# A change to a kernel

A Trainium2 kernel in Tile. Each change is traced through the code before it is run; then its result is given, and at the end why.

## The inputs

From the reference program:

~~~python
D_MODEL = 1024
BATCH = 1
SEQ = 2048
DEPTH = 1
MIX_WIDTH = D_MODEL
S5_WIDTH = D_MODEL // 4
S5_GROUP_DIM = 16
S5_GROUPS = S5_WIDTH // S5_GROUP_DIM
S5_STATE = 64
SSD_INNER = MIX_WIDTH - S5_WIDTH
SSD_HEAD_DIM = 64
SSD_HEADS = SSD_INNER // SSD_HEAD_DIM
SSD_GROUPS = 4
SSD_HPG = SSD_HEADS // SSD_GROUPS
SSD_STATE = 128
SSD_CONV = 4
SSD_CHUNK = 128
SSD_CONV_DIM = SSD_INNER + 2 * SSD_GROUPS * SSD_STATE
IN_COLS = S5_WIDTH + SSD_INNER + SSD_CONV_DIM + SSD_HEADS
MEM_LEN = 256
XA_HEADS = 4
XA_HEAD_DIM = D_MODEL // XA_HEADS
D_FF = 256 * ((8 * D_MODEL // 3 + 255) // 256)
FFN_CONV = 3
NORM_EPS = 1e-6
kernel_name = "hybrid_s5_ssd_xattn_convffn"
~~~

The reference program's inputs, by name, type and shape:

~~~text
x: float32 [1, 2048, 1024]
mem: float32 [1, 256, 1024]
mix_norm_w: float32 [1, 1024]
w_in: float32 [1, 1024, 2828]
s5_lambda_re: float32 [1, 16, 64]
s5_lambda_im: float32 [1, 16, 64]
s5_log_dt: float32 [1, 16]
s5_b_re: float32 [1, 16, 64, 16]
s5_b_im: float32 [1, 16, 64, 16]
s5_c_re: float32 [1, 16, 16, 64]
s5_c_im: float32 [1, 16, 16, 64]
s5_d: float32 [1, 256]
s5_w_glu: float32 [1, 256, 256]
ssd_conv_w: float32 [1, 4, 1792]
ssd_conv_b: float32 [1, 1792]
ssd_dt_bias: float32 [1, 12]
ssd_a_log: float32 [1, 12]
ssd_d: float32 [1, 12]
ssd_norm_w: float32 [1, 768]
w_out: float32 [1, 1024, 1024]
xa_norm_w: float32 [1, 1024]
mem_norm_w: float32 [1, 1024]
xa_wq: float32 [1, 1024, 1024]
xa_wk: float32 [1, 1024, 1024]
xa_wv: float32 [1, 1024, 1024]
xa_wo: float32 [1, 1024, 1024]
ffn_norm_w: float32 [1, 1024]
ffn_w_up: float32 [1, 1024, 5632]
ffn_conv_w: float32 [1, 3, 2816]
ffn_conv_b: float32 [1, 2816]
ffn_w_down: float32 [1, 2816, 1024]
final_norm_w: float32 [1024]
~~~

## The kernel

This version passes the check below. Parts that the changes do not touch are left out, as marked.

~~~python
from contextlib import ExitStack
import numpy as np
import concourse.bass as bass
import concourse.tile as tile
from concourse import mybir
from concourse.masks import make_identity
F32 = mybir.dt.float32
F32R = mybir.dt.float32r
I32 = mybir.dt.int32
AF = mybir.ActivationFunctionType
ALU = mybir.AluOpType
AX = mybir.AxisListType
P = 128
LOG2E = 1.4426950408889634
ROUND = 12582912.0
def flat(a):
    return a.rearrange("p a b -> p (a b)")
def bcol(a, n):
    return a.rearrange("p (a b) -> p a b", b=1).to_broadcast([a.shape[0], a.shape[1], n])
class Kit:
    def __init__(self, tc, cx, n_t, n_raw):
        self.tc, self.nc = tc, tc.nc
        self.V, self.S, self.G, self.TE = tc.nc.vector, tc.nc.scalar, tc.nc.gpsimd, tc.nc.tensor
        ep = cx.enter_context
        self.cp = ep(tc.tile_pool(name="const", bufs=1))
        self.dp = ep(tc.tile_pool(name="dram", bufs=1, space=bass.MemoryType.DRAM))
        self.rp = ep(tc.tile_pool(name="raw", bufs=n_raw))
        self.tp = ep(tc.tile_pool(name="t", bufs=n_t))
        self.pp = ep(tc.tile_pool(name="ps", bufs=8, space=bass.MemoryType.PSUM))
        self.sm = ep(tc.tile_pool(name="small", bufs=4))
        self.fg, self.bg = [], []
        nc = self.nc
        self.ident = self.cp.tile([P, P], F32, name="ident")
        make_identity(nc, self.ident)
        self.m05 = self.cp.tile([P, 1], F32, name="m05")
        nc.vector.memset(self.m05, -0.5)
    def raw(self, n=1024):
        return self.rp.tile([P, n], F32, tag="raw", name="raw")
    def t(self, dt=F32, n=512, p=P):
        return self.tp.tile([p, n], dt, tag="t", name="t")
    def ps(self):
        return self.pp.tile([P, 512], F32, tag="ps", name="ps")
    def step(self, n=1, m=1):
        for lst, k in ((self.fg, n), (self.bg, m)):
            for _ in range(k):
                while lst:
                    try:
                        next(lst[0])
                        break
                    except StopIteration:
                        lst.pop(0)
    def drain(self, bg=False):
        lst = self.bg if bg else self.fg
        while lst:
            try:
                next(lst[0])
            except StopIteration:
                lst.pop(0)
    def halves(self, src, hi, lo):
        self.S.activation(hi, src, AF.Copy)
        self.V.tensor_tensor(lo, src, hi.bitcast(F32), op=ALU.subtract)
    def split(self, src, n=512):
        hi, lo = self.t(F32R, n), self.t(F32R, n)
        self.halves(src, hi, lo)
        return hi, lo
    def split2(self, raw):
        return [self.split(raw[:, 0:512]), self.split(raw[:, 512:1024])]
    def load(self, src):
        raw = self.raw()
        self.nc.sync.dma_start(out=raw, in_=src)
        return raw
    def load2(self, src):
        return self.split2(self.load(src))
    def mm3(self, out, terms, first=True, last=True):
        n = len(terms)
        for i, (lh, ll, rh, rl) in enumerate(terms):
            self.TE.matmul(out, lh, rh, start=first and i == 0, stop=False)
            self.TE.matmul(out, lh, rl, start=False, stop=False)
            self.TE.matmul(out, ll, rh, start=False, stop=last and i == n - 1)
    def rstd(self, out, ss, scale, eps):
        n = out.shape[1]
        self.V.tensor_scalar(out, ss, scale, eps, op0=ALU.mult, op1=ALU.add)
        self.G.tensor_tensor(out, out, self.m05[:, 0:1].to_broadcast([P, n]), op=ALU.pow)
    def norm(self, x, xs, w):
        ss = self.sm.tile([P, 1], F32, tag="ss", name="ss")
        self.S.activation(xs, x, AF.Square, accum_out=ss)
        self.rstd(ss, ss, 1.0 / 1024, 1e-6)
        self.V.scalar_tensor_tensor(xs, x, ss[:, 0:1], w, op0=ALU.mult, op1=ALU.mult)
    def tr4(self, src, hf):
        p = self.ps()
        for q in range(4):
            c = (hf * 4 + q) * 128
            self.TE.transpose(p[:, q * 128:q * 128 + 128], src[:, c:c + 128], self.ident)
        return p
    def exp(self, pool, x, n, tag):
        V = self.V
        def t(nm, dt=F32):
            return pool.tile([P, n], dt, tag=f"{tag}{nm}", name=f"{tag}{nm}")
        r, kf, p, ki = t("r"), t("k"), t("p"), t("i", I32)
        V.tensor_scalar(r, x, -87.0, 88.0, op0=ALU.max, op1=ALU.min)
        V.tensor_scalar(kf, r, LOG2E, ROUND, op0=ALU.mult, op1=ALU.add)
        V.tensor_scalar(kf, kf, ROUND, None, op0=ALU.subtract)
# ... lines 103 to 105 left out
        V.tensor_tensor(p, p, r, op=ALU.mult)
        for c in (1 / 120., 1 / 24., 1 / 6., 0.5, 1.0):
            V.scalar_tensor_tensor(p, p, c, r, op0=ALU.add, op1=ALU.mult)
        V.tensor_scalar(kf, kf, 127.0, None, op0=ALU.add)
        V.tensor_copy(ki, kf)
        V.tensor_scalar(ki, ki, 23, None, op0=ALU.logical_shift_left)
        V.scalar_tensor_tensor(p, p, 1.0, ki.bitcast(F32), op0=ALU.add, op1=ALU.mult)
        return p
class MixerIn:
    def __init__(self, k, cx, a, dram, T):
        self.k, self.a, self.d, self.T, self.NB = k, a, dram, T, T // 512
        nc, tc, V, G = k.nc, k.tc, k.V, k.G
        ep = cx.enter_context
        def pool(nm, bufs):
# ... lines 120 to 125 stand in the diff
        self.cw = c([P, 14, 5], "cw")
        nc.sync.dma_start(out=self.cw, in_=a["ssd_cw"])
        V.tensor_scalar(self.cw, self.cw, 0.5, None, op0=ALU.mult)
        self.dtb = c([12, 1], "dtb")
        nc.sync.dma_start(out=self.dtb, in_=a["ssd_dtb"])
        self.D, self.nw = c([P, 6], "D"), c([P, 6], "nw")
        nc.sync.dma_start(out=self.D, in_=a["ssd_D"])
        nc.sync.dma_start(out=self.nw, in_=a["ssd_nw"])
        V.tensor_scalar(self.nw, self.nw, 0.5, None, op0=ALU.mult)
        al = c([P, 12], "al")
        G.dma_start(out=al, in_=a["ssd_alog"].partition_broadcast(P))
        self.na = c([P, 12], "na")
        V.tensor_scalar(self.na, k.exp(self.sp, al, 12, "ea"), -1.0, None, op0=ALU.mult)
        self.one = c([P, 1], "one")
        V.memset(self.one, 1.0)
        self.tri = c([P, P], "tri")
        V.memset(self.tri, 1.0)
        G.affine_select(out=self.tri, in_=self.tri, pattern=[[1, P]], compare_op=ALU.is_ge, fill=0.0, base=0, channel_multiplier=-1)
# ... lines 144 to 151 left out
        G.affine_select(out=self.last, in_=self.last, pattern=[[0, P]], compare_op=ALU.is_ge, fill=0.0, base=-127, channel_multiplier=1)
# ... lines 153 to 162 left out
        k.halves(wdr, self.wdh, self.wdl)
# ... lines 164 to 166 left out
        for q in self.pk:
            V.memset(q, 0.0)
        self.prev = [self.u() for i in range(2)]
        for q in self.prev:
            V.memset(q, 0.0)
    def u(self, n=384, dt=F32):
# ... lines 173 to 179 stand in the diff
    def norm1_direct(self):
        k = self.k
        hs = [(k.t(F32R), k.t(F32R)) for _ in range(8)]
        for t in range(4):
            xs = self.norm1(t)
            for hf in range(2):
                p = k.tr4(xs, hf)
                for q in range(4):
                    h, l = hs[hf * 4 + q]
                    s, pq = slice(t * 128, t * 128 + 128), p[:, q * 128:q * 128 + 128]
                    k.halves(pq, h[:, s], l[:, s])
        return hs
    def norm1_rest(self):
        k = self.k
        for t in range(4, self.T // 128):
            xs = self.norm1(t)
            yield
            yield
            ht = k.raw()
            for hf in range(2):
                k.S.activation(ht[:, hf * 512:hf * 512 + 512], k.tr4(xs, hf), AF.Copy)
# ... lines 201 to 211 stand in the diff
        self.fetch()
        p = k.ps()
        for part in range(2):
            h, l = w[part]
            k.mm3(p, [(h[:, q * 128:q * 128 + 128], l[:, q * 128:q * 128 + 128], *hs[part * 4 + q]) for q in range(4)], first=part == 0, last=part == 1)
            k.step()
        return p
    def fetch(self):
        if self.order:
            self.ahead.append(self.k.load2(self.a["w_in"][self.order.pop(0)]))
# ... lines 222 to 233 left out
        k.V.scalar_tensor_tensor(xc, th, 1.0, xc, op0=ALU.add, op1=ALU.mult)
        return xc
    def zgate(self, p, i):
# ... lines 237 to 239 left out
        z = self.zp.tile([P, 512], F32, tag=f"z{i}", name="z")
        k.V.scalar_tensor_tensor(z, th, 1.0, p, op0=ALU.add, op1=ALU.mult)
        return z
    def dtprep(self, hs, b):
        k, V, S, TE = self.k, self.k.V, self.k.S, self.k.TE
        p = k.ps()
        k.mm3(p[0:12, :], [(self.wdh[:, q * 12:q * 12 + 12], self.wdl[:, q * 12:q * 12 + 12], *hs[q]) for q in range(8)])
# ... lines 247 to 249 left out
        pt = k.ps()
        for c in range(4):
            TE.transpose(pt[:, c * 12:c * 12 + 12], df[:, c * 128:c * 128 + 128], k.ident[0:12, 0:12])
# ... lines 253 to 258 left out
        V.tensor_scalar(s, e, 2.0, None, op0=ALU.add)
        V.reciprocal(s, s)
        V.tensor_tensor(s, s, e, op=ALU.mult)
        V.tensor_tensor(s2, s, s, op=ALU.mult)
        V.tensor_scalar(q, s2, 1 / 15., 1 / 13., op0=ALU.mult, op1=ALU.add)
        V.tensor_tensor(q, q, s2, op=ALU.mult)
        for c in (1 / 11., 1 / 9., 1 / 7., 1 / 5., 1 / 3.):
            V.scalar_tensor_tensor(q, q, c, s2, op0=ALU.add, op1=ALU.mult)
        V.scalar_tensor_tensor(q, q, 1.0, s, op0=ALU.add, op1=ALU.mult)
        V.tensor_scalar(v, v, 0.0, None, op0=ALU.max)
        dt, da, acs, hr, nacs, E, cd = sm("dt"), sm("da"), sm("acs"), sm("hr", F32R), sm("nacs"), sm("E"), sm("cd")
        V.scalar_tensor_tensor(dt, q, 2.0, v, op0=ALU.mult, op1=ALU.add)
# ... lines 271 to 276 stand in the diff
        pk = self.pk[b % 2]
        V.tensor_copy(hr, acs)
        V.tensor_copy(pk[:, :, 0:12], r4(hr.bitcast(F32)))
        V.tensor_tensor(pk[:, :, 32:44], r4(acs), r4(hr.bitcast(F32)), op=ALU.subtract)
        yield
        pr = k.ps()
        for c in range(4):
            TE.transpose(pr[0:44, c * 128:c * 128 + 128], pk[:, c, :], k.ident)
        rows = k.t(F32R, p=44)
        S.activation(rows, pr[0:44, :], AF.Copy)
        V.tensor_scalar(nacs, acs, -1.0, None, op0=ALU.mult)
        S.activation(E, acs, AF.Exp)
        pc = k.ps()
        TE.matmul(pc[:, 0:48], self.last, acs, start=True, stop=True)
# ... lines 291 to 293 left out
    def ssd(self, b, pr, dd, xs, Bs, Cs, zs, sqacc):
        k, V, S, G, TE = self.k, self.k.V, self.k.S, self.k.G, self.k.TE
        r6 = lambda a: a.rearrange("p (a b) -> p a b", b=64)
        v6 = lambda a, c: bcol(a[:, c * 12 + pr * 6:c * 12 + pr * 6 + 6], 64)
        L = self.lp.tile([P, 4, 6, P], F32, tag="L", name="L")
        for hh in range(6):
            h = pr * 6 + hh
            p = k.ps()
            TE.matmul(p, self.sel[h], dd["rows"], start=True, stop=False)
# ... lines 303 to 309 stand in the diff
            cs = slice(c * 128, c * 128 + 128)
            px = k.ps()
            for i in range(3):
                TE.transpose(px[:, i * 128:i * 128 + 128], xs[i][:, cs], k.ident)
            xdt, xdd = self.u(), self.u()
            V.tensor_tensor(r6(xdt), r6(px[:, 0:384]), v6(dd["dt"], c), op=ALU.mult)
            V.tensor_tensor(r6(xdd), r6(xdt), L[:, c, :, 127:128].to_broadcast([P, 6, 64]), op=ALU.mult)
            pB = k.ps()
            for i in range(2):
                TE.transpose(pB[:, i * 128:i * 128 + 128], Bs[i][:, cs], k.ident)
            Bt = self.u(256)
            S.activation(Bt, pB[:, 0:256], AF.Copy)
            st[c] = [xdt, xdd, Bt]
        def stage_cb(c):
            cs = slice(c * 128, c * 128 + 128)
            pc = k.ps()
            for i in range(2):
                TE.matmul(pc[:, i * 128:i * 128 + 128], Bs[i][:, cs], Cs[i][:, cs], start=True, stop=True)
            M = [self.u() for _ in range(2)]
            for i in range(2):
                m3 = M[i].rearrange("p (h l) -> p h l", h=3)
                V.tensor_tensor(m3, L[:, c, i * 3:i * 3 + 3, :], pc[:, i * 128:i * 128 + 128].rearrange("p (h l) -> p h l", h=1).to_broadcast([P, 3, P]), op=ALU.mult)
            st[c].append(M)
        def stage_y(c):
            cs = slice(c * 128, c * 128 + 128)
            xdt, xdd, Bt, M = st[c]
            po = k.ps()
            for i in range(2):
                o = slice(i * 192, i * 192 + 192)
                TE.matmul(po[:, o], Cs[i][:, cs], self.prev[pr][:, o], start=True, stop=True)
            yo = self.u()
            V.tensor_tensor(r6(yo), r6(po[:, 0:384]), v6(dd["E"], c), op=ALU.mult)
            pS = k.ps()
            for i in range(2):
                o = slice(i * 192, i * 192 + 192)
                TE.matmul(pS[:, o], Bt[:, i * 128:i * 128 + 128], xdd[:, o], start=True, stop=True)
            np_ = self.u()
            V.tensor_tensor(r6(np_), r6(self.prev[pr]), v6(dd["cd"], c), op=ALU.mult)
            V.tensor_tensor(np_, pS[:, 0:384], np_, op=ALU.add)
            self.prev[pr] = np_
            pd = k.ps()
            for h in range(6):
                o = slice(h * 64, h * 64 + 64)
                TE.matmul(pd[:, o], M[h // 3][:, (h % 3) * 128:(h % 3) * 128 + 128], xdt[:, o], start=True, stop=True)
            V.tensor_tensor(yo, pd[:, 0:384], yo, op=ALU.add)
            st[c] = yo
        def stage_out(c):
            cs = slice(c * 128, c * 128 + 128)
            yo = st.pop(c)
            py = k.ps()
            for i in range(3):
                TE.transpose(py[:, i * 128:i * 128 + 128], yo[:, i * 128:i * 128 + 128], k.ident)
            for i in range(3):
                j = pr * 3 + i
                V.scalar_tensor_tensor(gt[i][:, cs], xs[i][:, cs], self.D[:, j:j + 1], py[:, i * 128:i * 128 + 128], op0=ALU.mult, op1=ALU.add)
                V.tensor_tensor(gt[i][:, cs], gt[i][:, cs], zs[j][:, cs], op=ALU.mult)
# ... lines 366 to 380 left out
        for i in range(3):
            j = pr * 3 + i
            if pr == 0 and i == 0:
                S.activation(sqacc, gt[i], AF.Square)
            else:
                sq = k.t()
                S.activation(sq, gt[i], AF.Square)
# ... lines 388 to 402 stand in the diff
        for pr in range(2):
            one += [2 + pr * 3 + i for i in range(3)] + [8 + pr * 3 + i for i in range(3)]
            for i in range(2):
                one += [14 + pr * 2 + i, 18 + pr * 2 + i]
        self.order, self.ahead = one * self.NB, []
        hs = self.norm1_direct()
        self.fetch()
        self.fetch()
# ... lines 411 to 418 stand in the diff
            for i in range(2):
                p = self.proj(hs, i)
                ut = k.t()
                k.S.activation(ut, p, AF.Copy)
                k.nc.scalar.dma_start(out=self.d["u"][i][:, b * 512:b * 512 + 512], in_=ut)
                next(dtp, None)
            for pr in range(2):
                if b == self.NB - 1 and pr == 1:
                    k.bg.append(last)
                for i in range(3):
                    zs[pr * 3 + i] = self.zgate(self.proj(hs, 2 + pr * 3 + i), pr * 3 + i)
                    next(dtp, None)
                xs = [self.conv(self.proj(hs, 8 + pr * 3 + i), pr * 3 + i) for i in range(3)]
# ... lines 432 to 437 stand in the diff
def s5_setup(k, a, d, up, NJ):
    nc, V, G, TE, S = k.nc, k.V, k.G, k.TE, k.S
    sp = d["s5p"]
    sm = lambda nm, dt=F32: sp.tile([P, 16], dt, tag="5" + nm, name=nm)
    def b16(x, n=16):
        return bcol(x, n)
# ... lines 444 to 446 left out
    G.dma_start(out=ld, in_=a["s5_ldt"].partition_broadcast(P))
# ... lines 448 to 454 left out
    x1, ph, kf = sm("x1"), sm("ph"), sm("kf")
    V.tensor_tensor(x1, lr, dt, op=ALU.mult)
    mag = k.exp(sp, x1, 16, "e2")
    V.tensor_tensor(ph, li, dt, op=ALU.mult)
    yield
    V.tensor_scalar(kf, ph, 0.6366197723675814, ROUND, op0=ALU.mult, op1=ALU.add)
    V.tensor_scalar(kf, kf, ROUND, None, op0=ALU.subtract)
# ... lines 462 to 465 left out
    V.tensor_scalar(k0, ki, 1, None, op0=ALU.bitwise_and)
    V.tensor_scalar(k1, ki, 2, None, op0=ALU.bitwise_and)
# ... lines 468 to 473 left out
    V.tensor_tensor(z, ph, ph, op=ALU.mult)
    V.tensor_scalar(s0, z, -1.9515295891e-4, 8.3321608736e-3, op0=ALU.mult, op1=ALU.add)
    V.tensor_tensor(s0, s0, z, op=ALU.mult)
    V.scalar_tensor_tensor(s0, s0, -1.6666654611e-1, z, op0=ALU.add, op1=ALU.mult)
    V.scalar_tensor_tensor(s0, s0, 1.0, ph, op0=ALU.add, op1=ALU.mult)
    V.tensor_scalar(c0, z, 2.443315711809948e-5, -1.388731625493765e-3, op0=ALU.mult, op1=ALU.add)
    V.tensor_tensor(c0, c0, z, op=ALU.mult)
    V.scalar_tensor_tensor(c0, c0, 4.166664568298827e-2, z, op0=ALU.add, op1=ALU.mult)
    V.scalar_tensor_tensor(c0, c0, -0.5, z, op0=ALU.add, op1=ALU.mult)
    V.tensor_scalar(c0, c0, 1.0, None, op0=ALU.add)
    sn, cs = sm("sn"), sm("cs")
    for out, p0, q0, op in ((sn, s0, c0, ALU.add), (cs, c0, s0, ALU.subtract)):
        V.tensor_tensor(out, p0, even, op=ALU.mult)
        V.tensor_tensor(t1, q0, odd, op=ALU.mult)
        V.tensor_tensor(out, out, t1, op=op)
        V.tensor_tensor(out, out, sg, op=ALU.mult)
# ... lines 490 to 493 left out
    V.tensor_tensor(Xr[:, :, 1], mag, cs, op=ALU.mult)
# ... lines 495 to 500 left out
        V.tensor_tensor(xr, br, ar, op=ALU.mult)
        V.tensor_tensor(t, bi, ai, op=ALU.mult)
        V.tensor_tensor(xr, xr, t, op=ALU.subtract)
        V.tensor_tensor(xi, br, ai, op=ALU.mult)
        V.tensor_tensor(t, bi, ar, op=ALU.mult)
        V.tensor_tensor(xi, xi, t, op=ALU.add)
# ... lines 507 to 514 left out
    V.tensor_tensor(den, lr, lr, op=ALU.mult)
    V.tensor_tensor(t1, li, li, op=ALU.mult)
    V.tensor_tensor(den, den, t1, op=ALU.add)
    V.reciprocal(den, den)
    ar, ai = Xr[:, :, 1], Xi[:, :, 1]
    V.tensor_scalar(a1, ar, 1.0, None, op0=ALU.subtract)
# ... lines 521 to 523 left out
        V.tensor_tensor(out, out, t1, op=op)
        V.tensor_tensor(out, out, den, op=ALU.mult)
    big = lambda nm: sp.tile([P, 16, 16], F32, tag="5" + nm, name=nm)
    b1, b2, Ca, Cb, Ba, Bb = (big(n) for n in ("b1", "b2", "Ca", "Cb", "Ba", "Bb"))
    t2 = up(256).rearrange("p (a b) -> p a b", a=16)
# ... lines 529 to 534 left out
    for out, p0, q0, op in ((Ba, b1, b2, ALU.add), (Bb, b2, b1, ALU.subtract)):
        V.tensor_tensor(out, p0, b16(fr), op=ALU.mult)
        V.tensor_tensor(t2, q0, b16(fi), op=ALU.mult)
        V.tensor_tensor(out, out, t2, op=op)
# ... lines 539 to 546 left out
        V.tensor_tensor(o4, m(A), n(X), op=ALU.mult)
        V.tensor_tensor(w4, m(B), n(Y), op=ALU.mult)
        V.tensor_tensor(o, o, w, op=op)
        return o
    def put(dst, src):
        G.dma_start(out=dst.rearrange("g p n -> p g n"), in_=src.rearrange("p (g n) -> p g n", g=4))
    for q in range(4):
        gs = slice(q * 4, q * 4 + 4)
# ... lines 555 to 560 left out
        p = k.ps()
        for i in range(4):
            g = q * 4 + i
            TE.matmul(p[0:16, i * 128:i * 128 + 16], Ba[:, g, :], Ca[:, g, :], start=True, stop=True)
            TE.matmul(p[0:16, i * 128 + 16:i * 128 + 128], Ba[:, g, :], C1[:, i * 128:i * 128 + 112], start=True, stop=True)
        Ks, td, Tt = k.t(p=16), sp.tile([16, 4, 16], F32, tag="td", name="td"), k.t()
# ... lines 567 to 570 left out
        G.memset(Tt, 0.0)
# ... lines 572 to 579 left out
        for w in range(2):
# ... lines 581 to 585 left out
            p = k.ps()
            for i in range(4):
                TE.transpose(p[:, i * 128:i * 128 + 128], WT[:, i * 128:i * 128 + 128], k.ident)
# ... lines 589 to 593 left out
    V.tensor_tensor(r8, mag, mag, op=ALU.mult)
    V.tensor_tensor(r8, r8, r8, op=ALU.mult)
    V.tensor_tensor(r8, r8, r8, op=ALU.mult)
    nst = NJ.bit_length() - 1
    Er, Ei = (sp.tile([P, nst + 3, 16], F32, tag=n, name=n) for n in ("Er", "Ei"))
    V.tensor_copy(Er[:, 0, :], cs)
# ... lines 600 to 602 left out
        V.tensor_tensor(t1, e, f, op=ALU.mult)
        V.tensor_scalar(Ei[:, q + 1, :], t1, 2.0, None, op0=ALU.mult)
        V.tensor_tensor(t1, e, e, op=ALU.mult)
        V.tensor_tensor(u1, f, f, op=ALU.mult)
# ... lines 607 to 630 left out
def stage_s5(k, a, d, T):
    nc, V, S, G, TE = k.nc, k.V, k.S, k.G, k.TE
    NJ = T // 8
    JH = NJ // 128
    with ExitStack() as cx:
        bp = cx.enter_context(k.tc.tile_pool(name="s5big", bufs=12, reuse_waits="tile"))
        big = lambda: bp.tile([P, 1024], F32, tag="b", name="b")
# ... lines 638 to 641 left out
        for jh in range(JH):
# ... lines 643 to 647 left out
            for s in range(0, 8, 2):
# ... lines 649 to 652 left out
                pv = p.rearrange("p (s h g c) -> p s h g c", s=2, h=2, g=8)
                for gh in range(2):
                    o = ut[jh, gh].rearrange("p (g s c) -> p s g c", g=8, s=8)[:, s:s + 2]
                    if gh:
                        S.activation(o, pv[:, :, gh], AF.Copy)
                    else:
                        V.tensor_copy(o, pv[:, :, gh])
# ... lines 660 to 662 left out
        def load(g):
            tab, ww, cct = k.t(), k.t(n=256), k.t(n=384)
            nc.sync.dma_start(out=tab, in_=d["tab"][g].rearrange("p a b -> p (a b)"))
            nc.sync.dma_start(out=ww, in_=d["ww"][g])
            nc.sync.dma_start(out=cct, in_=d["cct"][g])
            kons[g] = (tab, ww, cct)
        def inp(g):
            p = k.ps()
            for jh in range(JH):
                TE.transpose(p[:, jh * 128:jh * 128 + 128], ut[jh, g // 8][:, (g % 8) * 128:(g % 8) * 128 + 128], k.ident)
            us[g] = k.t(n=NJ)
            S.activation(us[g], p[:, 0:NJ], AF.Copy)
        def state(g):
            tab, ww, _ = kons[g]
            p = k.ps()
            for q in range(2):
                TE.matmul(p[:, q * NJ:q * NJ + NJ], ww[:, q * 128:q * 128 + 128], us[g], start=True, stop=True)
# ... lines 680 to 684 left out
            G.memset(p3[:, :, 0:1], 0.0)
            V.tensor_tensor(p3[:, :, 1:NJ + 1], R.rearrange("p (a j) -> p a j", a=1).to_broadcast([P, 2, NJ]), tab.rearrange("p (a j) -> p a j", a=2), op=ALU.mult)
            vs[g] = p3
        def outp(g):
            _, _, cct = kons.pop(g)
            p3, ug = vs.pop(g), us.pop(g)
            if g % 8 == 0:
                for jh in range(JH):
                    yt[jh, g // 8] = big()
            p = k.ps()
            for jh in range(JH):
                js, o = slice(jh * 128, jh * 128 + 128), p[:, jh * 128:jh * 128 + 128]
                TE.matmul(o, ug[:, js], cct[:, 256:384], start=True, stop=False)
                TE.matmul(o, p3[:, 0, js], cct[:, 0:128], start=False, stop=False)
                TE.matmul(o, p3[:, 1, js], cct[:, 128:256], start=False, stop=True)
# ... lines 700 to 703 left out
        def fin(i):
            for jh in range(JH):
                for b in range(2):
                    gf[i, jh * 2 + b] = k.t()
                for t4 in range(2):
                    p = k.ps()
                    for q in range(4):
                        t = t4 * 4 + q
                        TE.transpose(p[:, q * 128:q * 128 + 128], yt[jh, i][:, t * 128:t * 128 + 128], k.ident)
# ... lines 713 to 716 left out
        load(0)
        load(1)
# ... lines 719 to 723 left out
        for g in range(16):
            if g + 2 < 16:
                load(g + 2)
# ... lines 727 to 736 left out
        for b in range(T // 512):
            gs = [k.split(gf[i, b]) for i in range(2)]
            for o in range(2):
                p = k.ps()
                k.mm3(p, [(wgh[:, q * 256 + o * 128:q * 256 + o * 128 + 128], wgl[:, q * 256 + o * 128:q * 256 + o * 128 + 128], *gs[q]) for q in range(2)])
# ... lines 742 to 744 left out
                G.dma_start(out=d["yT"][b * 4:b * 4 + 4, :, o, :].rearrange("c p n -> p c n"), in_=th.rearrange("p (c n) -> p c n", c=4))
                yield
class Memory:
    def __init__(self, k, a, d):
        self.k, self.a, self.d = k, a, d
    def prep(self):
        k, nc = self.k, self.k.nc
        mw = k.raw()
        k.G.dma_start(out=mw, in_=self.a["mem_norm_w"].partition_broadcast(P))
        self.m = [(k.t(F32R), k.t(F32R)) for _ in range(4)]
        for t in range(2):
            x = k.load(self.a["mem"][t * 128:t * 128 + 128, :])
            xs = k.raw()
            k.norm(x, xs, mw)
            yield
            yield
            for hf in range(2):
                p = k.tr4(xs, hf)
                for q in range(2):
                    h, l = (v.rearrange("p (a m) -> p a m", a=2)[:, :, t * 128:t * 128 + 128] for v in self.m[hf * 2 + q])
                    k.halves(p[:, q * 256:q * 256 + 256].rearrange("p (a m) -> p a m", a=2), h, l)
                yield
    def proj(self, name, n=1):
        k = self.k
        out = [(k.t(F32R), k.t(F32R)) for _ in range(4)]
        for dt in range(8):
            w = k.load2(self.a[name][dt])
            p = k.ps()
            o = p[:, 0:256]
            for part in range(2):
                h, l = w[part]
                terms = []
                for q in range(4):
                    mh, ml = self.m[part * 2 + q // 2]
                    s = slice((q % 2) * 256, (q % 2) * 256 + 256)
                    terms.append((h[:, q * 128:q * 128 + 128], l[:, q * 128:q * 128 + 128], mh[:, s], ml[:, s]))
                k.mm3(o, terms, first=part == 0, last=part == 1)
                k.step(n)
            s = slice((dt % 2) * 256, (dt % 2) * 256 + 256)
            k.halves(o, out[dt // 2][0][:, s], out[dt // 2][1][:, s])
        return out
    def scores(self, K, n=1):
        k = self.k
        for h in range(4):
            W = [k.load2(self.a["wqT"][2 * h + q]) for q in range(2)]
            kh, kl = K[h]
            for f2 in range(4):
                p = k.ps()
                for q in range(2):
                    ft = f2 * 2 + q
                    terms = []
                    for e in range(2):
                        wh, wl = W[e][ft // 4]
                        ws, ks = slice((ft % 4) * 128, (ft % 4) * 128 + 128), slice(e * 256, e * 256 + 256)
                        terms.append((wh[:, ws], wl[:, ws], kh[:, ks], kl[:, ks]))
                    k.mm3(p[:, q * 256:q * 256 + 256], terms)
                go = k.t()
                k.S.activation(go, p, AF.Copy)
                k.nc.scalar.dma_start(out=self.d["G"][f2 * 2:f2 * 2 + 2, :, h * 256:h * 256 + 256].rearrange("a p n -> p a n"), in_=go.rearrange("p (a n) -> p a n", a=2))
                k.step(n)
    def values(self, Vt, n=1):
        k = self.k
        for h in range(4):
            W = [k.load2(self.a["wo"][2 * h + q]) for q in range(2)]
            vh, vl = Vt[h]
            for mt in range(2):
                for nh in range(2):
                    p = k.ps()
                    terms = []
                    for e in range(2):
                        s = slice(e * 256 + mt * 128, e * 256 + mt * 128 + 128)
                        terms.append((vh[:, s], vl[:, s], *W[e][nh]))
                    k.mm3(p, terms)
                    vo = k.t()
# ... lines 819 to 825 stand in the diff
    bp = ep(tc.tile_pool(name="bB", bufs=9, reuse_waits="tile"))
    t2p = ep(tc.tile_pool(name="bT", bufs=10, reuse_waits="tile"))
    big = lambda: bp.tile([P, 1024], F32, tag="b", name="b")
    r2 = lambda: t2p.tile([P, 512], F32R, tag="t2", name="t2")
    gp = ep(tc.tile_pool(name="bG", bufs=8, reuse_waits="tile"))
    xaw, ffw = big(), big()
    G.dma_start(out=xaw, in_=a["xa_norm_w"].partition_broadcast(P))
    G.dma_start(out=ffw, in_=a["ffn_norm_w"].partition_broadcast(P))
    def loadw(src):
        return [k.load2(src[kt]) for kt in range(8)]
    def evac(src):
        out = []
        for hf in range(2):
            p = k.tr4(src, hf)
            h, l = r2(), r2()
            k.halves(p, h, l)
            out.append((h, l))
        return out
    def proj(act, W, nh, kts):
        p = k.ps()
        terms = []
        for kt in kts:
            h, l = act[kt // 4]
            s = slice((kt % 4) * 128, (kt % 4) * 128 + 128)
# ... lines 850 to 890 stand in the diff
        ss, rs = (k.sm.tile([P, 1], F32, tag=n, name=n) for n in ("sq", "rq"))
        S.activation(xs, x, AF.Square, accum_out=ss)
        k.rstd(rs, ss, 256.0 / 1024, 256.0 * 1e-6)
        V.tensor_tensor(xs, x, xaw, op=ALU.mult)
        st[t] = [x, rs, evac(xs)]
    def scores(t, mid=None):
        x, rs, act = st[t]
        pe = big()
        mx, su = (k.sm.tile([P, 4], F32, tag=n, name=n) for n in ("mx", "su"))
        for nh in range(2):
            if nh and mid:
                mid()
            p = proj(act, Gw, nh, range(8))
            m2, s2 = mx[:, 2 * nh:2 * nh + 2], su[:, 2 * nh:2 * nh + 2]
            V.tensor_reduce(m2, p.rearrange("p (a b) -> p a b", a=2), axis=AX.X, op=ALU.max)
            V.tensor_scalar(m2, m2, rs[:, 0:1], -1.0, op0=ALU.mult, op1=ALU.mult)
            for j in range(2):
                h = 2 * nh + j
                S.activation(pe[:, h * 256:h * 256 + 256], p[:, j * 256:j * 256 + 256], AF.Exp, bias=mx[:, h:h + 1], scale=rs[:, 0:1], accum_out=su[:, h:h + 1])
            V.reciprocal(s2, s2)
            for j in range(2):
                h = 2 * nh + j
                V.tensor_scalar(pe[:, h * 256:h * 256 + 256], pe[:, h * 256:h * 256 + 256], su[:, h:h + 1], None, op0=ALU.mult)
        st[t] = [x, pe]
    def turn(t):
        st[t][1] = evac(st[t][1])
    def pv(t, mid=None):
        x, act = st[t]
        for nh in range(2):
            if nh and mid:
                mid()
            s = slice(nh * 512, nh * 512 + 512)
            V.tensor_tensor(x[:, s], proj(act, Vw, nh, range(8)), x[:, s], op=ALU.add)
        G.dma_start(out=d["x2"][t * 128:t * 128 + 128, :], in_=x)
        xs = k.raw()
        k.norm(x, xs, ffw)
        st[t] = [xs]
    def h3(t):
        xs, = st.pop(t)
        ht = big()
        for hf in range(2):
# ... lines 932 to 938 stand in the diff
    for t in range(NT):
        if t + 1 < NT:
            scores(t + 1, lambda: turn(t))
        else:
# ... lines 943 to 956 stand in the diff
    nc.sync.dma_start(out=cw, in_=a["ffn_cw"])
    fw = xp.tile([P, 1024], F32, tag="x", name="fw")
# ... lines 959 to 968 stand in the diff
                    r0 = b * BT + t * 128
                    nc.sync.dma_start(out=acc[t], in_=d["x2"][r0:r0 + 128, :])
# ... lines 971 to 983 stand in the diff
            for s in range(2):
                for h in range(NH):
                    p = ps[s][h] = k.ps()
                    terms = []
                    for kt in range(8):
                        wh, wl = wu[s][kt // 4]
                        c = slice((kt % 4) * 128, (kt % 4) * 128 + 128)
                        terms.append((wh[:, c], wl[:, c], *hs[kt][h]))
                    k.mm3(p, terms)
# ... lines 993 to 998 stand in the diff
                V.tensor_scalar(c, gb[h][:, 2:514], cw[:, i, 2:3], cw[:, i, 3:4], op0=ALU.mult, op1=ALU.add)
                for q in (1, 0):
# ... lines 1001 to 1018 stand in the diff
            S.activation(xs, acc[t], AF.Square, accum_out=ss)
# ... lines 1020 to 1029 stand in the diff
        d = dict(h1T=D([T // 512, P, 4096], "h1T"), G=D([8, P, 1024], "Gd"), VW=D([8, P, 1024], "VWd"), u=D([2, P, T], "ud"),
                 yT=D([T // 128, P, 8, 128], "yTd"), x1=D([T, 1024], "x1d"), x2=D([T, 1024], "x2d"), h3T=D([T // 1024, 8, P, 1024], "h3Td"),
                 tab=D([16, P, 2, NJ], "tabd"), ww=D([16, P, 256], "wwd"), cct=D([16, P, 384], "cctd"),
                 rs=k.cp.tile([P, T // 128], F32, name="rs"), r8=k.cp.tile([P, 16], F32, name="r8"))
        mem = Memory(k, a, d)
        with ExitStack() as c2:
            d["s5p"] = c2.enter_context(tc.tile_pool(name="s5p", bufs=1))
            mix = MixerIn(k, c2, a, d, T)
            k.bg.append(s5_setup(k, a, d, mix.u, NJ))
            mix.run(mem.prep())
# ... lines 1040 to 1054 stand in the diff
    cat = np.concatenate
    tiles = lambda w: w.reshape(8, 128, -1, 128).transpose(2, 1, 0, 3).reshape(-1, 128, 1024)
    rows = lambda w: w.reshape(-1, 128, 1024)
    w, wu = z("w_in"), z("ffn_w_up")
    bre, bim, cre, cim = z("s5_b_re").transpose(1, 0, 2), z("s5_b_im").transpose(1, 0, 2), z("s5_c_re").transpose(2, 0, 1), z("s5_c_im").transpose(2, 0, 1)
    o = dict(
# ... lines 1061 to 1063 left out
        wk=tiles(z("xa_wk")), wv=tiles(z("xa_wv")), wqT=rows(z("xa_wq").T), wo=rows(z("xa_wo")), w_out=rows(z("w_out")),
        w_up=wu.reshape(8, 128, 2, 22, 128).transpose(3, 2, 1, 0, 4).reshape(22, 2, 128, 1024), w_down=rows(z("ffn_w_down")),
        ffn_cw=cat([z("ffn_conv_w"), a["ffn_conv_b"]]).reshape(4, 22, 128).transpose(2, 1, 0),
        ssd_cw=cat([z("ssd_conv_w"), a["ssd_conv_b"]]).reshape(5, 14, 128).transpose(2, 1, 0),
        ssd_dtb=z("ssd_dt_bias")[:, None], ssd_alog=z("ssd_a_log"), ssd_D=np.repeat(z("ssd_d"), 64).reshape(6, 128).T, ssd_nw=z("ssd_norm_w").reshape(6, 128).T,
        s5_lre=cat([z("s5_lambda_re").T] * 2), s5_lim=cat([z("s5_lambda_im").T] * 2), s5_ldt=z("s5_log_dt"),
        s5_b1=cat([bre, bim]), s5_b2=cat([bim, bre]), s5_c1=cat([cre, cim]), s5_c2=cat([cim, cre]), s5_dT=z("s5_d").reshape(16, 16).T,
        w_glu=z("s5_w_glu").reshape(2, 128, 256).transpose(1, 0, 2).reshape(128, 512))
    return {n: np.ascontiguousarray(v) for n, v in o.items()}
def kernel(**inputs):
# ... lines 1074 to 1076 left out
    T = a["x"].shape[0]
# ... lines 1078 to 1080 left out
    out = nc.dram_tensor("out", (T, 1024), F32, kind="ExternalOutput").ap()
    with tile.TileContext(nc) as tc:
        trunk(tc, aps, out, T)
    r = _run(nc, [arrays], core_ids=[0])
    return r.results[0]["out"].reshape(1, T, 1024)
~~~

## The check

Each version is built for the chip and then run in the instruction-level simulator with its race detector on. The run must end, and the outputs must be finite and agree with the reference within bounds. A version can fail by a data race, a semaphore race, a deadlock, NaN or inf, wrong values, a read of memory that it has not written, or a refusal by the build. The simulator fills memory that was never written with NaN and refuses most reads of bytes that still belong to an earlier tile. Tile gives a tile its slot at its first write; tiles of one tag take their slots in the order in which the code first writes them, while other ready work may be reordered; a deadlock over slots is found when the kernel is built. The race detector takes semaphore waits and drains, with what follows from them, as order. Queue order serves between TensorE's matmuls and transposes, except in the row-tile case below; on another engine it does not order a compute instruction's write after an earlier compute instruction's read, whatever the distance. It also counts as data races, when nothing orders them, two engines on one PSUM bank and 32-partition quadrant, reads included; two matmuls from different row tiles of one tiling mode into one bank and quadrant; and two Pool instructions in which different Q7 cores both read or both write the same 16 partitions, the cores being counted from each operand's start partition. A wait on an engine's compute instruction covers its earlier compute instructions. Most reads of SBUF or PSUM bytes last written under another tensor's name are refused, padding included.

## Change 1, to the kernel above

~~~diff
--- before.py
+++ after.py
@@ -120,6 +120,10 @@
             return ep(tc.tile_pool(name="a" + nm, bufs=bufs, reuse_waits="tile"))
         self.cp, self.up, self.zp, self.sp, self.lp = pool("C", 1), pool("U", 15), pool("Z", 1), pool("S", 2), pool("L", 1)
         cp = self.cp
+        x3 = flat(self.lp.tile([P, 4, 6, P], F32, tag="L", name="L").rearrange("p c h l -> p c (h l)"))
+        self.x0 = [x3[:, 0:1024], x3[:, 1024:2048], x3[:, 2048:3072], k.raw()]
+        for t in range(4):
+            nc.sync.dma_start(out=self.x0[t], in_=a["x"][t * 128:t * 128 + 128, :])
         c = lambda shape, nm, dt=F32: cp.tile(shape, dt, name=nm)
         self.xw = k.raw()
         G.dma_start(out=self.xw, in_=a["mix_norm_w"].partition_broadcast(P))
@@ -173,7 +177,7 @@
         return self.up.tile([P, n], dt, tag="u", name="u")
     def norm1(self, t):
         k = self.k
-        x = k.load(self.a["x"][t * 128:t * 128 + 128, :])
+        x = self.x0[t] if t < 4 else k.load(self.a["x"][t * 128:t * 128 + 128, :])
         xs = k.raw()
         k.norm(x, xs, self.xw)
         return xs
@@ -201,11 +205,12 @@
                 yield
             b, o = divmod(t * 128, 512)
             k.nc.scalar.dma_start(out=self.d["h1T"][b].rearrange("p (a n) -> p a n", a=8)[:, :, o:o + 128], in_=ht.rearrange("p (a n) -> p a n", a=8))
-    def load_h(self, b):
-        hs = []
-        for c in range(4):
-            hs += self.k.load2(self.d["h1T"][b][:, c * 1024:c * 1024 + 1024])
-        return hs
+    def fetch_h(self, b, cs):
+        out = []
+        for c in cs:
+            out.append(self.k.t())
+            self.k.nc.sync.dma_start(out=out[-1], in_=self.d["h1T"][b][:, c * 512:c * 512 + 512])
+        return out
     def proj(self, hs, i):
         k = self.k
         w = self.ahead.pop(0)
@@ -271,6 +276,8 @@
         r4 = lambda a: a.rearrange("p (a b) -> p a b", b=12)
         V.tensor_tensor(r4(da), r4(dt), self.na.rearrange("p (a b) -> p a b", a=1).to_broadcast([P, 4, 12]), op=ALU.mult)
         yield
+        yield
+        yield
         pa = k.ps()
         TE.matmul(pa[:, 0:48], self.tri, da, start=True, stop=True)
         V.tensor_copy(acs, pa[:, 0:48])
@@ -303,7 +310,8 @@
             TE.matmul(p, self.idr, self.mask, start=False, stop=True)
             for c in range(4):
                 S.activation(L[:, c, hh, :], p[:, c * 128:c * 128 + 128], AF.Exp, bias=dd["nacs"][:, c * 12 + h:c * 12 + h + 1])
-            yield
+            if hh % 2:
+                yield
         gt = [k.t() for _ in range(3)]
         st = {}
         def stage_in(c):
@@ -388,15 +396,18 @@
                 V.tensor_tensor(sqacc, sqacc, sq, op=ALU.add)
             S.activation(gt[i], gt[i], AF.Copy, scale=self.nw[:, j:j + 1])
             k.nc.scalar.dma_start(out=self.d["yT"][b * 4:b * 4 + 4, :, 2 + j, :].rearrange("c p n -> p c n"), in_=gt[i].rearrange("p (c n) -> p c n", c=4))
-            yield
+        yield
         if pr == 1:
-            for _ in range(4):
-                yield
-            pq = k.ps()
-            for c in range(4):
-                TE.matmul(pq[:, c:c + 1], sqacc[:, c * 128:c * 128 + 128], self.one, start=True, stop=True)
-            k.rstd(self.d["rs"][:, b * 4:b * 4 + 4], pq[:, 0:4], 0.25 / 768, 1e-6)
-            yield
+            k.bg.insert(0, self.ssq(b, sqacc))
+    def ssq(self, b, sqacc):
+        k = self.k
+        yield
+        yield
+        pq = k.ps()
+        for c in range(4):
+            k.TE.matmul(pq[:, c:c + 1], sqacc[:, c * 128:c * 128 + 128], self.one, start=True, stop=True)
+        k.rstd(self.d["rs"][:, b * 4:b * 4 + 4], pq[:, 0:4], 0.25 / 768, 1e-6)
+        yield
     def run(self, last):
         k = self.k
         one = [0, 1]
@@ -411,8 +422,10 @@
         k.bg.insert(0, self.norm1_rest())
         for b in range(self.NB):
             if b:
-                hs = self.load_h(b)
-            sqacc = self.zp.tile([P, 512], F32, tag="sqa", name="sqa")
+                hs = [k.split(raw) for raw in hraw]
+                hs += [k.split(raw) for raw in self.fetch_h(b, range(4, 8))]
+                k.step(4)
+            sqacc = self.zp.tile([P, 512], F32, tag="sqa", name="sqa", bufs=2)
             zs = [None] * 6
             dtp = self.dtprep(hs, b)
             next(dtp)
@@ -432,6 +445,8 @@
                 Bs, Cs = [], []
                 for i in range(2):
                     Bs.append(self.conv(self.proj(hs, 14 + pr * 2 + i), 6 + pr * 2 + i))
+                    if pr == 1 and i == 1 and b + 1 < self.NB:
+                        hraw = self.fetch_h(b + 1, range(4))
                     Cs.append(self.conv(self.proj(hs, 18 + pr * 2 + i), 10 + pr * 2 + i))
                 k.drain()
                 k.fg.append(self.ssd(b, pr, self.dd, xs, Bs, Cs, zs, sqacc))
@@ -819,7 +834,7 @@
                     k.S.activation(vo, p, AF.Copy)
                     k.nc.scalar.dma_start(out=self.d["VW"][2 * h + mt][:, nh * 512:nh * 512 + 512], in_=vo)
                     k.step(n)
-def stage_b(k, cx, a, d, T, BT=1024):
+def stage_b(k, cx, a, d, T, early, BT=1024):
     nc, tc, V, S, G = k.nc, k.tc, k.V, k.S, k.G
     NT = T // 128
     ep = cx.enter_context
@@ -850,41 +865,8 @@
             terms.append((h[:, s], l[:, s], *W[kt][nh]))
         k.mm3(p, terms)
         return p
-    W = loadw(a["w_out"])
-    ys = {}
-    def yprep(t):
-        raw = k.load(d["yT"][t].rearrange("p a b -> p (a b)"))
-        act = []
-        for hf in range(2):
-            h, l = r2(), r2()
-            k.halves(raw[:, hf * 512:hf * 512 + 512], h, l)
-            act.append((h, l))
-        x = big()
-        nc.sync.dma_start(out=x, in_=a["x"][t * 128:t * 128 + 128, :])
-        ys[t] = (act, x)
-    yprep(0)
-    yprep(1)
+    st = {}
     Gw = []
-    for t in range(NT):
-        if t + 2 < NT:
-            yprep(t + 2)
-        act, x = ys.pop(t)
-        for nh in range(2):
-            s = slice(nh * 512, nh * 512 + 512)
-            p2 = proj(act, W, nh, range(2, 8))
-            p1 = proj(act, W, nh, [0, 1])
-            V.scalar_tensor_tensor(x[:, s], p2, d["rs"][:, t:t + 1], x[:, s], op0=ALU.mult, op1=ALU.add)
-            V.scalar_tensor_tensor(x[:, s], p1, 0.5, x[:, s], op0=ALU.mult, op1=ALU.add)
-        G.dma_start(out=d["x1"][t * 128:t * 128 + 128, :], in_=x)
-        if t >= NT - 8:
-            kt = t - (NT - 8)
-            raw, pair = k.load(d["G"][kt]), []
-            for nh in range(2):
-                h, l = (gp.tile([P, 512], F32R, tag="g", name="g") if kt >= 6 else k.t(F32R) for _ in range(2))
-                k.halves(raw[:, nh * 512:nh * 512 + 512], h, l)
-                pair.append((h, l))
-            Gw.append(pair)
-    st = {}
     def prep(t):
         x, xs = big(), k.raw()
         nc.sync.dma_start(out=x, in_=d["x1"][t * 128:t * 128 + 128, :])
@@ -932,7 +914,41 @@
             S.activation(ht[:, hf * 512:hf * 512 + 512], k.tr4(xs, hf), AF.Copy)
         b, o = divmod(t * 128, BT)
         nc.scalar.dma_start(out=d["h3T"][b].rearrange("kt p n -> p kt n")[:, :, o:o + 128], in_=ht.rearrange("p (a n) -> p a n", a=8))
-    prep(0)
+    W = loadw(a["w_out"])
+    ys = {}
+    def yprep(t):
+        raw = k.load(d["yT"][t].rearrange("p a b -> p (a b)"))
+        act = []
+        for hf in range(2):
+            h, l = r2(), r2()
+            k.halves(raw[:, hf * 512:hf * 512 + 512], h, l)
+            act.append((h, l))
+        x = big()
+        nc.sync.dma_start(out=x, in_=a["x"][t * 128:t * 128 + 128, :])
+        ys[t] = (act, x)
+    yprep(0)
+    yprep(1)
+    for t in range(NT):
+        if t + 2 < NT:
+            yprep(t + 2)
+        act, x = ys.pop(t)
+        for nh in range(2):
+            s = slice(nh * 512, nh * 512 + 512)
+            p2 = proj(act, W, nh, range(2, 8))
+            p1 = proj(act, W, nh, [0, 1])
+            V.scalar_tensor_tensor(x[:, s], p2, d["rs"][:, t:t + 1], x[:, s], op0=ALU.mult, op1=ALU.add)
+            V.scalar_tensor_tensor(x[:, s], p1, 0.5, x[:, s], op0=ALU.mult, op1=ALU.add)
+        G.dma_start(out=d["x1"][t * 128:t * 128 + 128, :], in_=x)
+        if t == NT - 2:
+            prep(0)
+        if t >= NT - 8:
+            kt = t - (NT - 8)
+            raw, pair = k.load(d["G"][kt]), []
+            for nh in range(2):
+                h, l = (gp.tile([P, 512], F32R, tag="g", name="g") if kt in (5, 6) else k.t(F32R) for _ in range(2))
+                k.halves(raw[:, nh * 512:nh * 512 + 512], h, l)
+                pair.append((h, l))
+            Gw.append(pair)
     scores(0)
     Vw = loadw(d["VW"])
     prep(1)
@@ -943,14 +959,30 @@
             turn(t)
         if t >= 1:
             h3(t - 1)
-        pv(t, (lambda: prep(t + 2)) if t + 2 < NT else None)
-    h3(NT - 1)
-def stage_c(k, cx, a, d, out, T, NF=22, BT=1024, GR=2):
+        if t == NT - 1:
+            early.send(None)
+        pv(t, (lambda: prep(t + 2)) if t + 2 < NT else (lambda: early.send(None)) if t == NT - 1 else None)
+    return lambda: h3(NT - 1)
+class Early:
+    def __init__(self, k, a, d):
+        self.load = lambda kt: k.load2(d["h3T"][0, kt])
+        self.wu = lambda s: k.load2(a["w_up"][0, s])
+        self.got, self.n = [], 0
+    def send(self, _):
+        self.n += 1
+        if self.n == 1:
+            self.w = [self.wu(s) for s in range(2)]
+            self.got += [self.load(kt) for kt in range(2)]
+        elif self.n == 2:
+            self.got += [self.load(kt) for kt in range(2, 5)]
+        else:
+            self.got += [self.load(kt) for kt in range(5, 8)]
+def stage_c(k, cx, a, d, out, T, first, tail, NF=22, BT=1024, GR=2):
     nc, tc, V, S, G = k.nc, k.tc, k.V, k.S, k.G
-    NH, NT = BT // 512, BT // 128
+    NH, NT, NB = BT // 512, BT // 128, T // BT
     ep = cx.enter_context
     xp = ep(tc.tile_pool(name="cX", bufs=NT + 1, reuse_waits="tile"))
-    t2p = ep(tc.tile_pool(name="cT", bufs=12, reuse_waits="tile"))
+    t2p = ep(tc.tile_pool(name="cT", bufs=18, reuse_waits="tile"))
     cp = ep(tc.tile_pool(name="cC", bufs=1, reuse_waits="tile"))
     t2 = lambda n=512, dt=F32: t2p.tile([P, n], dt, tag="t2", name="t2")
     cw = cp.tile([P, NF, 4], F32, name="cw")
@@ -959,10 +991,12 @@
     G.dma_start(out=fw, in_=a["final_norm_w"].partition_broadcast(P))
     halo = cp.tile([P, NF, 2], F32, name="halo")
     V.memset(halo, 0.0)
-    for b in range(T // BT):
-        hs = [k.load2(d["h3T"][b, kt]) for kt in range(8)]
+    first.send(None)
+    hs, wu = first.got, first.w
+    for b in range(NB):
         acc = [None] * NT
-        def down(grp):
+        def down(ids, acts):
+            wd = [k.load2(a["w_down"][i]) for i in ids]
             for t in range(NT):
                 if acc[t] is None:
                     acc[t] = xp.tile([P, 1024], F32, tag="x", name="acc")
@@ -971,13 +1005,11 @@
                 s = slice((t % 4) * 128, (t % 4) * 128 + 128)
                 for nh in range(2):
                     p = k.ps()
-                    k.mm3(p, [(ah[t // 4][0][:, s], ah[t // 4][1][:, s], *wd[nh]) for ah, wd in grp])
+                    k.mm3(p, [(ah[t // 4][0][:, s], ah[t // 4][1][:, s], *w[nh]) for ah, w in zip(acts, wd)])
                     o = acc[t][:, nh * 512:nh * 512 + 512]
                     V.tensor_tensor(o, p, o, op=ALU.add)
-        pend, cur = None, []
+        pend, ids, acts = [], [], []
         for i in range(NF):
-            wu = [k.load2(a["w_up"][i, s]) for s in range(2)]
-            wd = k.load2(a["w_down"][i])
             ps = [[None] * NH for _ in range(2)]
             gb = [t2(514) for _ in range(NH)]
             act = []
@@ -993,6 +1025,11 @@
                     if s == 0:
                         G.tensor_copy(gb[h][:, 0:2], halo[:, i, :] if h == 0 else gb[h - 1][:, 512:514])
                         S.activation(gb[h][:, 2:514], p, AF.Copy)
+            if tail:
+                tail()
+                tail = None
+            if i + 1 < NF:
+                wu = [k.load2(a["w_up"][i + 1, s]) for s in range(2)]
             G.tensor_copy(halo[:, i, :], gb[NH - 1][:, 512:514])
             for h in range(NH):
                 c = t2()
@@ -1001,18 +1038,22 @@
                     V.scalar_tensor_tensor(c, gb[h][:, q:q + 512], cw[:, i, q:q + 1], c, op0=ALU.mult, op1=ALU.add)
                 S.activation(c, c, AF.Silu)
                 V.tensor_tensor(c, c, ps[1][h], op=ALU.mult)
-                ah, al = k.t(F32R), k.t(F32R)
+                ah, al = t2(dt=F32R), t2(dt=F32R)
                 k.halves(c, ah, al)
                 act.append((ah, al))
-            cur.append((act, wd))
+            ids.append(i)
+            acts.append(act)
             if pend:
-                down(pend)
-                pend = None
-            if len(cur) == GR:
-                pend, cur = cur, []
-        for grp in (pend, cur):
-            if grp:
-                down(grp)
+                down(*pend)
+                pend = []
+            if len(ids) == GR:
+                pend, ids, acts = (ids, acts), [], []
+        if b + 1 < NB:
+            hs = [k.load2(d["h3T"][b + 1, kt]) for kt in range(8)]
+            wu = [k.load2(a["w_up"][0, s]) for s in range(2)]
+        for grp in (pend, (ids, acts)):
+            if grp and grp[0]:
+                down(*grp)
         for t in range(NT):
             xs = k.raw()
             ss = k.sm.tile([P, 1], F32, tag="ss", name="ss")
@@ -1020,10 +1061,10 @@
             k.rstd(ss, ss, 1.0 / 1024, 1e-6)
             V.scalar_tensor_tensor(xs, acc[t], ss[:, 0:1], fw, op0=ALU.mult, op1=ALU.mult)
             r0 = b * BT + t * 128
-            nc.sync.dma_start(out=out[r0:r0 + 128, :], in_=xs)
+            G.dma_start(out=out[r0:r0 + 128, :], in_=xs)
 def trunk(tc, a, out, T):
     with ExitStack() as cx:
-        k = Kit(tc, cx, 58, 4)
+        k = Kit(tc, cx, 57, 4)
         nc = k.nc
         D = lambda shape, nm: k.dp.tile(shape, F32, name=nm)
         NJ = T // 8
@@ -1040,15 +1081,18 @@
             k.drain(bg=True)
             K = mem.proj("wk")
             k.drain()
+            k.drain(bg=True)
         k.fg.append(stage_s5(k, a, d, T))
         Vt = mem.proj("wv", 2)
         mem.scores(K, 2)
         mem.values(Vt, 2)
         k.drain()
         with ExitStack() as c2:
-            stage_b(k, c2, a, d, T)
+            first = Early(k, a, d)
+            tail = stage_b(k, c2, a, d, T, first)
+            tail()
         with ExitStack() as c2:
-            stage_c(k, c2, a, d, out, T)
+            stage_c(k, c2, a, d, out, T, first, None)
 def layout(inp):
     a = {n: np.asarray(v) for n, v in inp.items()}
     z = lambda n: a[n][0]
~~~

### Trace

1. Hunks in order.
- `__init__`: a new tile of tag "L" (pool aL, bufs 1) holds `x0[0..2]`. `x0[3]` is a `k.raw()` tile. Four sync DMAs fill them ahead of `xw`.
- `norm1` reads `x0[t]` for t < 4.
- `load_h` becomes `fetch_h`, which loads 512-column pieces of `h1T` into tag "t".
- `dtprep` gains two yields; the L loop of `ssd` yields on odd `hh` only.
- The `ssd` tail becomes the bg generator `ssq`; "sqa" gets bufs 2.
- `run` fetches `hraw` inside the previous block and adds `k.step(4)`.
- `stage_b`: the w_out loop moves below the helpers, `prep(0)` runs at t = 14, "g" tiles serve kt 5 and 6, `early.send` is called twice.
- `Early` preloads `w_up[0]` and `h3T[0]` into tag "t".
- `stage_c`: cT bufs 12 to 18, `ah`/`al` move to "t2", `wd` loads inside `down`, the output DMA moves to GpSimd.
- `trunk`: "t" bufs 58 to 57, "raw" stays at 4, a second bg drain.

2. Raw pool at the start, 4 slots. `x0[3]` takes one and `xw` a second; `wdr` is allocated in lines left out. `norm1_direct` takes `xs` per t, released after `tr4`. `x0[3]` is released after `k.norm` at t = 3. Holders: `x0[3]`, `xw`, one `xs`, one spare. Before the change the holders were `xw`, `x`, `xs`. This fits. `x3` is 4·6·128 = 3072 columns, exactly three pieces of 1024. The first `L` of `ssd` is written long after norm1(2) has read `x0[2]`, so the single slot is free.

3. Does `hraw` read written bytes? At b = 0, pr = 1, i = 1, `fetch_h(1, range(4))` reads `h1T[1][:, 0:2048]`, written by `norm1_rest` for t = 4..7. Each t has four yields (two after norm1, one per hf), and the store of t is emitted on bg step 4(t−3)+1, so t = 7 on step 17. `proj` steps twice. Projections before the fetch: 2 + 10 + (3+3+2+1) = 21, which is 42 steps. At b = 1 the need is t = 11, step 33; at b = 2, t = 15, step 49. All are met, since `norm1_rest` sits at the head of bg. Piece c covers columns c·512 of the `(a n)` layout, the same order that `load_h` gave.

4. Is `self.dd` ready? `next(dtp)` runs once, twice in the u loop and three times in pr = 0: six calls before `ssd(b, 0)`. Printed yields: one after `da`, two new ones, one after `pk`. By the printed yields alone, call 5 would run the last printed segment. Lines 291 to 293 are left out; by the printed yields alone, one call would remain spare.

5. `ssq`. `ssd(b,1)` writes `sqacc`, then inserts `ssq` at the head of bg, which needs three steps. `ssd(b,1)` ends by the drain in (b+1, pr 0) at the latest. `sqacc` of b+1 goes to the other slot; that of b+2 is first written more than 40 steps later. For b = 3, the `k.drain()` then the new `k.drain(bg=True)` emit `ssq` inside `c2`, before `stage_b` reads `rs`. Closed by that drain.

6. Tag "t" in `run`, 57 slots. At block entry old `hs` (16) has had its last readers emitted, `hraw` holds 4, `ahead` 8, new `hs` grows to 16, and `ssd(b−1,1)` holds `rows`, `gt` and possibly xs/Bs/Cs (7). Sum about 40 live. At the `hraw` fetch: 16 + 12 weights + 4 + two sets of conv outputs 14 + `rows`, `gt` 5 = 51, plus bg. At b = 3, where `last` takes 8, no `hraw` is fetched. It is tight, with no printed excess.

7. "t" in the w_out loop. `W` holds 8·4 = 32 until t = 15. `Gw` in "t": kt 0..4 at t = 8..12 gives 20, total 52. kt 5, 6 use 8 "g" slots, exactly bufs 8. kt 7 comes after the last read of `W` at t = 15. Peak 52 of 57 (`gf` of stage_s5 is finished). Then `Gw` 24 + `Vw` 32 = 56 ≤ 57.

8. `prep(0)` at t = 14. `x1[0]` was stored at t = 0. "t2" in bT, 10 slots: `ys[15]` holds 4, `ys[14]` is released, `evac` takes 4: 8. "b", 9 slots: `xaw`, `ffw`, x15, x14, x0. Both fit.

9. `early.send` at t = 15. `scores(15)` was emitted at t = 14, so the 24 `Gw` slots free. Send 1: `w` 8 + `got` 8 = 16; with `Vw` 32 this makes 48. Send 2 is `mid` of `pv(15)`, between nh = 0 and nh = 1: 12 more tiles. A naive sum is 48 + 12 = 60 > 57. Does it deadlock? `proj(act, Vw, 0, ...)` reads `W[kt][0]` only, and each half is its own pair of tiles from `split2`. After nh = 0 of t = 15 those 16 tiles have no later reader: 16 + 16 + 12 = 44. Send 3 adds 12 with `Vw` gone: 40. `h3T[0]` comes from `h3(0..7)`, all emitted by t = 8.

10. Raw in `pv`/`h3`. `xs` of `pv(15)` is held until `tail()`, which runs inside `stage_b`'s context. Send 2 precedes that allocation, and `xs` of 14 was read by `h3(14)`. Three or more slots rotate. No cycle.

11. "t" in `stage_c`. Steady state: `hs` 32 + next `wu` 8 + `wd` 8 = 48. The next `wu` is written after the current one's matmuls are emitted. End of b = 0: i = 21 sets `pend` to (20, 21), new `hs` 32 + `wu` 8, old `hs` released after i = 21's matmuls, then `wd` 8: 48. `(ids, acts)` is empty and `grp[0]` skips it.

12. "t2" in cT, 18 slots. At i = 2: `pend` acts 8, `gb` 2, then c0, ah0, al0, c1, ah1, al1, with c0 and gb0 freed along the way; peak at most 16. At i = 3: acts 4 + 8. This fits. The flattened `wu[s]`, `hs[kt][h]` shapes match `load2`.

13. SBUF. Tile sizes: the largest printed "t" tile is 2048 B; "t2" is 514·4 = 2056, padded to 2080 if padding is 32 B. stage_c after: t 57·2048 = 116736, raw 16384, cX 9·4096 = 36864, cT 18·2080 = 37440; sum 207424. Small items: ident 512, m05, rs, r8 about 160, cw 352, halo 192, "small" five tags × 4 × 32 = 640; about 209.3 KB. stage_b before, passing: 118784 + 16384 + 36864 + 20480 + 16384 = 208896 plus about 1.3 KB = 210.2 KB. The new stage_c total lies below that passing total and below about 208 KiB, the usable size in the Trainium skill, page "SBUF — State Buffer". The "t" tile of `p3` is allocated in lines left out; a larger slot raises both totals alike. MixerIn: +2048 for "sqa", −1 "t" slot, net zero.

14. Output DMA on GpSimd: a plain fp32 copy from `xs`, no cast. Its Pool neighbours are the `rstd` pow on `ss` and other DMAs, with data dependencies tracked by Tile; the form equals the `x1` and `x2` stores, which follow the same compute.

15. Weighing. No printed line gives a certain fault. Possible ones rank: a slot deadlock on "t" in `run` (step 6, partly unseen), then SBUF in stage_c (step 13). The riskiest new access is send 2 in `pv(15)`, closed by `*W[kt][nh]` releasing the nh = 0 halves. The forecast is a pass.

Verdict before the run: it passes the check (chance of passing: 66 in 100).

### Result

The version passed the check.

## Why change 1 passed

A near version deadlocked:

~~~text
DeadlockException: Deadlock detected!
Tile td_3120 (needed by I-3123, InstTensorTensor from kernel.py::578) is waiting for a slot of tag 'td' (without tag= or offset=, a tile's tag is its name) of pool 's5p' (bufs=1); all of that tag's slots are held by td_2695.
Tile raw_1841 (needed by I-1842, InstDMACopy from kernel.py::70) is waiting for a slot of tag 'raw' (without tag= or offset=, a tile's tag is its name) of pool 'raw' (bufs=4); all of that tag's slots are held by raw_116, raw_1835, raw_1837, raw_1839.
If the tiles on a line above must be live at the same time, raise bufs= for their tag or give some of them another tag.
  line 1109, in kernel: with tile.TileContext(nc) as tc:
~~~

From that version to this one (the hunks that bear on the fault; 4 others are left out):

~~~diff
--- before.py
+++ after.py
@@ -206,6 +206,10 @@
             b, o = divmod(t * 128, 512)
             k.nc.scalar.dma_start(out=self.d["h1T"][b].rearrange("p (a n) -> p a n", a=8)[:, :, o:o + 128], in_=ht.rearrange("p (a n) -> p a n", a=8))
-    def fetch_h(self, b):
-        return [self.k.load(self.d["h1T"][b][:, c * 1024:c * 1024 + 1024]) for c in range(4)]
+    def fetch_h(self, b, cs):
+        out = []
+        for c in cs:
+            out.append(self.k.t())
+            self.k.nc.sync.dma_start(out=out[-1], in_=self.d["h1T"][b][:, c * 512:c * 512 + 512])
+        return out
     def proj(self, hs, i):
         k = self.k
@@ -419,5 +423,6 @@
         for b in range(self.NB):
             if b:
-                hs = [pair for raw in hraw for pair in k.split2(raw)]
+                hs = [k.split(raw) for raw in hraw]
+                hs += [k.split(raw) for raw in self.fetch_h(b, range(4, 8))]
                 k.step(4)
             sqacc = self.zp.tile([P, 512], F32, tag="sqa", name="sqa", bufs=2)
@@ -442,5 +447,5 @@
                     Bs.append(self.conv(self.proj(hs, 14 + pr * 2 + i), 6 + pr * 2 + i))
                     if pr == 1 and i == 1 and b + 1 < self.NB:
-                        hraw = self.fetch_h(b + 1)
+                        hraw = self.fetch_h(b + 1, range(4))
                     Cs.append(self.conv(self.proj(hs, 18 + pr * 2 + i), 10 + pr * 2 + i))
                 k.drain()
~~~

The weak place is the prefetch of `h1T[b + 1]` inside block b, whose tiles stay unread until the next block's splits. The near version loaded them as four `k.load` tiles of tag "raw", which has 4 slots. The message names raw_1841 waiting while raw_116, raw_1835, raw_1837 and raw_1839 hold the slots. Line 70 is the DMA of `load`, and the numbers 1835 to 1841 step by two with no split between them, so these are the four prefetch loads, the fourth waiting; raw_116 is likely `xw`.

At b = 0 the fetch comes after 21 projections, 42 bg steps, while `norm1(15)`, the last reader of `xw`, is emitted at step 45. Its own `k.load` must be written after the fourth prefetch tile, so `xw` cannot be released. The three loaded tiles are released only by `split2`, whose "t" tiles are ordered behind splits of later "raw" loads. The rule is the check's: tiles of one tag are first written in code order, and live tiles must fit `bufs`, as the message says. The td line is likely a consequence.

`out.append(self.k.t())` keeps this version right: `fetch_h(b + 1, range(4))` holds four of 57 "t" slots and no "raw" slot. The original kernel also held `xw`, but `load_h` used `load2`, which splits each tile at once.

On a chip. No chip run of this version is shown, and a pass in the simulator leaves that open.

The trace in hindsight. Step 6 miscounts: by the printed code `rows` and `gt` are 1 + 3 = 4 tiles, not 5, and at the fetch the second set still lacks `Cs[1]`, so 51 is too high by its own items. Steps 6 to 12, the slot counts, decided it; step 6 counted `hraw` in "t", where the fix lies. Its total of 51 rested on a guess about where `conv` allocates, in left-out lines; step 4 rested on unseen yields of `dtprep`, and step 13 on guessed padding and the unseen `p3` tile. The build and run settle these: no deadlock on "t", `dd` ready, stage_c fits. Step 15 ranked a slot deadlock on "t" in `run` first and called send 2 in `pv(15)` the riskiest new access, but the near run broke on "raw", at the `hraw` prefetch, and no step counted "raw" at that point. Whether a single unsplit early load would deadlock is not run.

To carry over. When a load is moved ahead so that its tiles stay unread across other work, count the tag's slots at that point, including long-lived holders such as `xw`, and check whether the releasing reader needs a tile that the code writes after the waiting one.
